# A change to a kernel

A Trainium2 kernel in raw Bass. Each change is traced through the code before it is run; then its result is given, and at the end why.

## The inputs

From the reference program:

~~~python
D_MODEL = 1024
BATCH = 1
SEQ = 512
DEPTH = 1
GRID_W = 64
PLE_DIM = 256
ATT_HEADS = 8
ATT_KV_HEADS = 2
HEAD_DIM = 128
Q_BLOCK = 128
ROPE_THETA = 10000.0
DN_HEADS = 8
DN_DK = 128
DN_DV = 128
CONV_K = 5
CHUNK = 64
EPS = 1e-6
ATT_W = ATT_HEADS * HEAD_DIM
KV_W = ATT_KV_HEADS * HEAD_DIM
DN_KW = DN_HEADS * DN_DK
DN_VW = DN_HEADS * DN_DV
IN_SIZES = (ATT_W, KV_W, KV_W, ATT_W,
            DN_KW, DN_KW, DN_VW, 2 * DN_HEADS, 2 * DN_HEADS, DN_VW,
            D_MODEL, D_MODEL)
IN_W = ATT_W + 2 * KV_W + ATT_W + 2 * DN_KW + DN_VW + 4 * DN_HEADS + DN_VW + 2 * D_MODEL
DEPTH_2 = 2
N_MIXERS = 2
SB_HEADS = 16
SB_HEAD_DIM = D_MODEL // SB_HEADS
DIFF_HEADS = 8
DIFF_HEAD_DIM = D_MODEL // (2 * DIFF_HEADS)
DIFF_V_DIM = 2 * DIFF_HEAD_DIM
ROPE_THETA_2 = 500000.0
ROT_DIM = DIFF_HEAD_DIM // 4
D_FF = -(-8 * D_MODEL // (3 * 256)) * 256
NEG_INF = -1e30
N_SB = (DEPTH_2 + 1) // 2
N_DIFF = DEPTH_2 // 2
_drawn_inputs = setup_inputs
def setup_inputs(seed=0):
    out = dict(first_inputs(seed))
    for name, value in second_inputs(seed + 1).items():
        if name != "x":
            out[name + "_2"] = value
    return out
def setup_inputs(seed=0):
    import zlib
    import numpy as np
    out = dict(_drawn_inputs(seed))
    spreads = {}
    factors = {'q_norm': 8.0,
     'k_norm': 8.0,
     'dn_norm': 3.491,
     'norm_post': 3.733,
     'ple_norm': 4.334,
     'attn_norm_2': 4.256,
     'q_norm_2': 8.0,
     'k_norm_2': 8.0,
     'lambda_q1_2': 4.366,
     'lambda_k1_2': 3.401,
     'lambda_q2_2': 3.251,
     'lambda_k2_2': 8.0,
     'sub_norm_2': 146.119,
     'ffn_norm_2': 4.393}
    for name, (base, spread) in spreads.items():
        noise = np.random.default_rng([zlib.crc32(name.encode()), seed]).standard_normal(out[name].shape)
        drawn = base * np.exp(spread * noise) if base else spread * noise
        out[name] = __import__('jax').numpy.asarray(drawn.astype(out[name].dtype))
    for name, factor in factors.items():
        out[name] = (out[name] * factor).astype(out[name].dtype)
    return out
~~~

## The kernel

This version passes the check below. Parts that the changes do not touch are left out, as marked.

~~~python
import math
from contextlib import ExitStack
import numpy as np
import concourse.bass as bass
from concourse import mybir
F32 = mybir.dt.float32
F32R = mybir.dt.float32r
BF16 = mybir.dt.bfloat16
I32 = mybir.dt.int32
ALU = mybir.AluOpType
ACT = mybir.ActivationFunctionType
AX_X = mybir.AxisListType.X
S = 512
# ... lines 14 to 39 left out
PE_B, DV_B, AC_B, PO_B = 0.86, 0.69, 0.62, 1.25
PE_S2 = 0.46
PE_S, DV_S, AC_S, PO_S = 0.21, 0.34, 0.3, 0.6
MUL, MUL_H = 0.228, 0.117
# ... lines 44 to 50 stand in the diff
MARGIN_1 = 0.0
PRIORITY = {"tail": -2, "deca": -4, "silu": -3, "egat": -3, "att": -2, "conv": -1, "con2": -1, "scan": 0, "out": 1, "prep": 2, "rows": 2, "gate": 3, "load": 4, "halv": 4,
            "rope": 5}
# ... lines 54 to 57 left out
        self.kind, self.key, self.n = kind, key, n
# ... lines 59 to 61 left out
class Slots:
    def __init__(self, n):
        self.held, self.before, self.i = [False] * n, [None] * n, -1
    def ready(self):
        return not all(self.held)
    def take(self):
        n = len(self.held)
        i = next(j % n for j in range(self.i + 1, self.i + 1 + n) if not self.held[j % n])
        self.i, self.held[i] = i, True
        return i, self.before[i]
    def give(self, i, by):
        self.held[i], self.before[i] = False, by
# ... lines 74 to 79 left out
    def take(self):
        i = min((i for i, h in enumerate(self.held) if not h), key=lambda i: self.free_at[i])
        self.held[i] = True
        b = self.ids[i]
        self.order.uses[b] += 1
        self.order.fills[b] += self.told
        u = Use(b, self.order.uses[b], self.order.fills[b])
        u.slot, u.t, u.home = i, self.free_at[i], self
        return u
    def give(self, u):
        self.held[u.slot] = False
        self.free_at[u.slot] = self.order.bank_free[u.b] = self.order.now
class Operand:
    def __init__(self, sem, hi, lo):
        self.sem, self.hi, self.lo = sem, hi, lo
# ... lines 95 to 97 left out
        self.steps, self.at, self.count = [], {}, {}
# ... lines 99 to 104 left out
    def behind(self, *steps):
        self.now = max([self.now] + [s.t for s in steps if s])
    def due(self, t):
        return self.forced or t <= self.clock["PE"] - self.margin
    def add(self, kind, *key, cost=(), after=0.0, u=None):
        n = self.count[kind] = self.count.get(kind, 0) + 1
        st = Step(kind, key, n)
        self.steps.append(st)
        self.at[(kind,) + key] = st
        t = max(self.now, after)
        if u:
            st.u, t = u, max(t, u.t)
        if cost and cost[0][0] == "PE" and self.aside != (kind not in ONE_PASS):
            self.aside = not self.aside
            self.clock["PE"] += CHANGE
        for q, c in cost:
            t = self.clock[q] = max(self.clock[q], t + (HOP if cost[0][0] != "PE" or t > self.now else 0.0)) + c
            if q == "PE" and kind[:3] == "lv_":
                t += TAIL_32
        self.now = st.t = t
        return st
# ... lines 126 to 162 left out
        while any(self.lanes[k][0] for k in (names or list(self.lanes)) if k in self.lanes):
# ... lines 164 to 177 left out
    def flush(self, keep=0):
        while len(self.later) > keep:
            self.later.pop(0)()
def arrange(o, n_pairs):
# ... lines 182 to 227 left out
    def gemm_of(op, order, dones, banks=main):
        o.until(lambda: banks.ready(len(dones)))
        us = [banks.take() for _ in dones]
# ... lines 231 to 240 left out
    def gemm_half(op, where, first, half_done=None, banks=(main, main)):
# ... lines 242 to 246 left out
        for h in range(2):
            if h == 0 or half_done:
                o.until(lambda: banks[h].ready(2))
                us = [banks[h].take() for _ in range(2)]
# ... lines 251 to 305 left out
    def banked(kind, *key, cost, hold=False, bank=None):
        u = (bank or ring).take()
        st = o.add(kind, *key, cost=cost, u=u)
        if not hold:
            (bank or ring).give(u)
        return st
    o.main("start")
    raw_h, k_uses = Operand("u_lo", "u_h", "u_l"), []
    for a in range(4):
        o.clock["AC"] = max(o.clock["AC"], 6.0 + 2.1 * a)
        split(0, [a])
        for k in (2 * a, 2 * a + 1):
            st = o.main("u_x", k, cost=[("AC", AC_B), ("DV", DV_B)])
            raw_h.ready[k], raw_h.t[k] = ("u_lo", st.n), st.t
# ... lines 320 to 326 stand in the diff
        tmp.taken, old = tmp.take()
        o.behind(old)
        st = o.add("ar_in", key, cost=[("AC", AC_B)] * 3, after=u.t)
        st.u, st.old = u, old
        t_in, turned = o.now, o.add("ar_dma", key, cost=[("DMA", 4.0)])
        tmp.n += 1
        turned.u, turned.done = u, ("ar_dma1" if key == "k1" else "ar_dma", 32 * tmp.n)
        o.now = t_in
    def rope_lane(key, u):
        tmp = k1_tmp if key == "k1" else rope_tmp
# ... lines 337 to 342 left out
        i, turned = tmp.taken, o.at["ar_dma", key]
        o.behind(o.at["ar_in", key])
        yield "DV"
        o.add("ar_lo", key, cost=[("DV", DV_B)])
        yield "PE"
        while not ring.ready():
            yield "PE"
        banked("ar_ss", key, cost=[("PE", PE_S2), ("AC", AC_B), ("AC", AC_B)])
        o.behind(turned)
# ... lines 352 to 366 stand in the diff
            if key[0] == "k":
                k_uses.append(u)
            o.spawn("rope1" if key == "k1" else "rope", rope_lane(key, u))
# ... lines 370 to 372 left out
    us = [kbanks.take(), kbanks.take()]
    for k in range(KT):
        for u in us:
# ... lines 376 to 378 left out
    for u, key in zip(us, ("k0", "k1")):
# ... lines 380 to 439 left out
    def decay_lane():
# ... lines 441 to 456 left out
        t_row = o.now
        for d in range(2):
            o.now = t_row
# ... lines 460 to 473 stand in the diff
            while not ring.ready((qb > 0) + (qb < 4)):
                yield hint
            if qb > 1:
                while not uo and (("gate_cum",) not in o.at or not obank_att.ready()):
                    yield hint
                uo = uo or obank_att.take()
                o.behind(o.at["at_t", hd, qb - 2])
                o.add("at_o", hd, qb - 2, cost=[("PE", 0.9)], u=uo)
            t = max(o.now, o.at["at_n", hd, qb - 1].t) if qb else o.now
            if qb:
# ... lines 484 to 491 stand in the diff
                yield "DV"
                o.add("at_n", hd, qb, cost=[("DV", 0.15), ("DV", 0.5)])
        o.behind(o.at["at_t", hd, 3])
# ... lines 495 to 501 stand in the diff
        st = o.add("at_m", hd, cost=[("DV", DV_B)])
        st.u, st.i = uo, o.at["az_out", hd].i
        ua_outs[st.i] += 1
        st.out_n = ua_outs[st.i]
        obank_att.give(uo)
        ua_slots.give(st.i, st)
    def silu_lane(kind, hd, u, i, old):
        for j in range(3):
            yield "AC"
            st = o.add(kind + "_sig", hd, j, cost=[("AC", AC_B)], after=u.t)
            st.u, st.i, st.old = u, i, old
        yield "DV"
        st = o.add(kind + "_out", hd, cost=[("DV", DV_B)])
        st.u, st.i = u, i
# ... lines 516 to 531 left out
        hd, what = i % 8, "qkv"[i // 8]
# ... lines 533 to 548 left out
        st = o.add("cv_act", i, cost=[("DV", DV_B)])
        st.ia, st.ip, st.lane, st.lane_n = ia, ip, lane, sigs[lane]
# ... lines 551 to 570 left out
        st = o.add("cv_sq", i, cost=[("AC", AC_B), ("AC", AC_B)])
        st.ia, st.ip, st.ih, st.h_old = ia, ip, ih, h_old
        yield "DV"
        st = o.add("cv_lo", i, cost=[("DV", DV_B)])
        st.ip, st.ih = ip, ih
# ... lines 576 to 582 left out
        st = banked("cv_r", i, cost=[("PE", PE_S2), ("AC", AC_B), ("AC", AC_B)])
        st.ip, st.ih = ip, ih
        sq_hi.give(ih, st)
        yield "DV"
        st = o.add("cv_n", i, cost=[("DV", DV_B)])
        st.ia, st.ip, st.hd, st.what = ia, ip, hd, what
        st.keep = kept[hd] if what == "k" else None
# ... lines 590 to 617 left out
    def prep_lane(hd):
# ... lines 619 to 622 left out
        _, w_old = work.take()
        ikeep, k_old = kept[hd]
        o.behind(w_old, o.at["cv_n", hd], o.at["cv_n", 8 + hd])
        def add(kind, *key, cost, ring_=True, hold=False):
            st = banked(kind, *key, cost=cost, hold=hold) if ring_ else o.add(kind, *key, cost=cost)
            st.hd, st.keep, st.k_old, st.w_old, st.ib = hd, ikeep, k_old, w_old, decays[hd]
            return st
# ... lines 630 to 640 left out
        st = add("pr_kk", hd, cost=[("PE", 1.7), ("DV", 2 * DV_B), ("DV", 8 * DV_S)], hold=True)
        st.u2 = ring.take()
# ... lines 643 to 665 left out
        st = add("lv_p2", hd, cost=[("PE", 0.64), ("DV", 1.65)], hold=True)
        st.u2 = ring.take()
# ... lines 668 to 676 left out
        st = add("lv_q2", hd, cost=[("PE", 0.61), ("DV", 0.82)])
# ... lines 678 to 686 left out
        def add(kind, s, cost, banked_=True):
            st = banked(kind, hd, s, cost=cost, bank=scan_bank) if banked_ else o.add(kind, hd, s, cost=cost)
            st.hd, st.s, st.keep, st.ou = hd, s, ikeep, ou
            return st
# ... lines 691 to 717 left out
        st = o.add("on_a", hd, cost=[("AC", AC_B)] * 3)
        st.u = ou
# ... lines 720 to 726 left out
        st = banked("on_b", hd, cost=[("PE", PE_S2), ("AC", AC_B), ("AC", AC_B), ("DV", DV_B), ("DV", DV_B)])
        dz_slots.give(hd % 2, st)
    early = Slots(1)
    def early_lane(m, u):
# ... lines 731 to 733 left out
        _, old = early.take()
# ... lines 735 to 748 left out
    for hd in range(8):
# ... lines 750 to 785 left out
        for which in ("ya", "yd"):
# ... lines 787 to 808 left out
        st = o.add("re_hi", which, k, cost=[("AC", AC_B)])
        st.i, st.ld = ld.i, ld
        yield "DV"
        st = o.add("re_lo", which, k, cost=[("DV", DV_B)])
        st.i = ld.i
# ... lines 814 to 843 left out
    for which in ("att", "dn"):
# ... lines 845 to 877 left out
        st = o.main("sq", name, k, cost=[("AC", AC_B)])
        st.src, st.k, st.name, st.first, st.i, st.adder = src, k, name, n == 0, n % 2, None
        st.old, st.last = s["free"][n % 2], s["add"] or ("sq", st.n)
# ... lines 881 to 889 left out
        st = o.main("rstd", name, cost=[("PE", PE_B), ("AC", AC_B), ("AC", AC_B)])
        st.u, st.name, st.last, st.tail = banks.take(), name, sums[name]["add"], sums[name]["tail"]
# ... lines 892 to 947 left out
        st = o.main("fd", name, k, cost=[("AC", AC_B)])
        st.k, st.name = k, name
# ... lines 950 to 958 left out
        st = o.add("z_sig", m, half, cost=[("AC", AC_H)] * 3, after=u.t)
        st.u, st.i, st.old = u, i, old
        u.home.give(u)
        yield
        st = o.add("z_out", m, half, cost=[("DV", DV_H)])
        st.i = i
        yield
        st = o.add("sq", "z", m, half, cost=[("AC", AC_H)])
        st.src, st.k, st.name, st.first, st.i, st.adder = "y", m, "z", False, j, None
        st.old = sums["z"]["free"][j]
    def z_scale(half):
        st = o.add("rstd", "z", half, cost=[("PE", 3 * PE_H), ("AC", AC_H), ("AC", AC_H)])
        st.u, st.name, st.last = ones_bank.take(), "z", sums["z"]["add"]
        st.tail = [o.at["sq", "z", m, half] for m in (6, 7)]
# ... lines 973 to 1024 left out
        while not all(key in o.at for key in ready):
# ... lines 1026 to 1030 left out
        st = o.add("os_lo", name, k, cost=[("DV", DV_B)])
# ... lines 1032 to 1101 left out
    qk, sp, wt, hi = Slots(3), Slots(3), Slots(2), Slots(2)
# ... lines 1103 to 1105 left out
        while m not in qk_of:
# ... lines 1107 to 1138 left out
    acc, factors = {"n": 0}, Slots(4)
    def stick_back(m):
        while m not in qk_of:
            yield
        for kb in range(4):
# ... lines 1144 to 1183 left out
            uo = obs.take()
# ... lines 1185 to 1202 left out
    for m in range(KT):
# ... lines 1204 to 1220 left out
        if m == 0:
            us = gemm_half(h1, lambda j, k: 2 * k + j, 6, None, (Banks(o, [side[1], side[3]]),))
# ... lines 1223 to 1236 left out
        for _ in range(12):
# ... lines 1238 to 1249 left out
    qk, rope_tmp, turns = Slots(3), Slots(2), [0, 0]
# ... lines 1251 to 1259 left out
        st = o.add("br_in", which, m, cost=[("DV", DV_B), ("AC", AC_B)], after=u.t)
        st.u, st.which, st.old, st.i = u, which, t_old, i
# ... lines 1262 to 1275 left out
        st = o.add("br_out", which, m, cost=[("DV", DV_B), ("DV", DV_B)])
        st.which, st.iqk, st.old, st.i = which, iqk, old, i
# ... lines 1278 to 1285 left out
        for qb in range(4):
# ... lines 1287 to 1298 left out
    def mix_lane(m, qb, ip, iat, at_old, iqk):
# ... lines 1300 to 1302 left out
        st = o.add("df_p", m, qb, cost=[("DV", 0.15), ("DV", 0.15), ("DV", 0.15 + 0.3 * f), ("DV", 0.15 + 0.54 * f)])
        st.ip = ip
# ... lines 1305 to 1308 left out
        st = banked("df_t", m, qb, cost=[("PE", 0.11 * (qb + 1)), (engine, 0.2 + 0.5 * f)])
        st.ip, st.iat, st.old = ip, iat, at_old
# ... lines 1311 to 1317 left out
        _, on_old = on_slot.take()
        o.behind(on_old)
        yield "AC PE"
        st = banked("df_o", m, cost=[("PE", 2.2), ("AC", AC_B), ("AC", AC_B)], bank=obk)
        st.iat, st.old = iat, on_old
# ... lines 1323 to 1328 left out
        st = o.add("df_out", m, cost=[("DV", DV_B)])
# ... lines 1330 to 1333 left out
        behind = [("df_out", m)] + [("br_out", "k", 7)] * (m > 2) + [("v_out", 1, 3, 3)] * (m == 7)
# ... lines 1335 to 1339 left out
        for which in "qk":
# ... lines 1341 to 1350 left out
def build(nc, wstream, wba, consts, vecs, cossin, pos, xT, pT, outT):
# ... lines 1352 to 1354 left out
    steps, at = order.steps, order.at
    ctx = ExitStack()
    with ctx:
# ... lines 1358 to 1360 left out
        def sem(name):
            if name not in named:
                named[name] = ctx.enter_context(nc.semaphore(name))
            return named[name]
        filled = [sem(f"filled{b}") for b in range(8)]
# ... lines 1366 to 1368 left out
        with nc.sbuf_tensor("x", [128, KT, S], F32) as x:
# ... lines 1370 to 1374 left out
        with nc.sbuf_tensor("arena", [128, NA, S], F32) as arena:
            pass
        arena_r = sb("arena_r", [128, NA, S], F32R)
        with nc.sbuf_tensor("pad", [128, 2, S], F32) as pad:
            pass
        pad_r = sb("pad_r", [128, 2, S], F32R)
        with nc.sbuf_tensor("GS", [128, 2, S], F32) as GS:
            pass
        GS_r = sb("GS_r", [128, 2, S], F32R)
        with nc.sbuf_tensor("on_t", [128, 2, S], F32) as on_t:
            pass
        on_r = sb("on_r", [128, 2, S], F32R)
        with nc.sbuf_tensor("rv", [128, 2, 2, 128], F32) as rv:
            pass
        rv_r = sb("rv_r", [128, S], F32R)
        with nc.sbuf_tensor("st", [128, 2, 2, 128], F32) as st:
# ... lines 1391 to 1403 left out
        psum = [ps[:, i, :] for i in range(8)]
# ... lines 1405 to 1408 left out
        def A(i, n=None):
            return arena[:, i, :] if n is None else arena[:, i:i + n, :]
        def R(i):
            return arena_r[:, i, :]
# ... lines 1413 to 1435 left out
        def wide(i, n):
            return arena[:, i:i + n, :].rearrange("p a b -> p (a b)").rearrange("p (t n) -> p t n", t=4)
# ... lines 1438 to 1441 left out
        HI = {"hh": [hh[:, k, :] for k in range(KT)], "hl": [hl[:, k, :] for k in range(KT)]}
        for name, first, n in (("ya_h", 0, 8), ("ya_l", 18, 8), ("yd_h", 9, 8), ("mix_h", 0, 8),
                               ("mix_l", 27, 8), ("p_h", 20, 2), ("p_l", 22, 2), ("f_h", 0, 11), ("f_l", 11, 11)):
            HI[name] = [R(first + k) for k in range(n)]
        HI["u_h"] = [R(i) for i in (0, 1, 2, 5, 6, 7, 8, 9)]
        HI["u_l"] = [R(i) for i in (10, 11, 14, 15, 16, 17, 18, 19)]
        sq_acc, sq_tmp, h_rs, h_tmp, k_in = A(22), (A(23), A(24), A(20), A(26)), A(25), (A(20), A(26)), (A(23), A(24))
        HI["yd_l"] = [R(17)] + [R(35 + k) for k in range(6)] + [R(8)]
        HI["oa_h"] = [pad_r[:, 0, :], pad_r[:, 1, :], on_r[:, 0, :], on_r[:, 1, :]] + [R(34 + k) for k in range(4)]
# ... lines 1451 to 1463 stand in the diff
        pad_of, on_o, on_e = [pad[:, 0, :], pad[:, 1, :], X[2], X[4]], A(39), on_t[:, 0, :]
        pad_lo, on_lo, on_hi = [pad_r[:, 0, :], pad_r[:, 1, :], x_r[:, 2, :], x_r[:, 4, :]], on_r[:, 0, :], R(47)
        cv_hi, ar_parts, k1_parts = [R(45), R(46)], (R(44), R(35)), (R(43), R(32))
        def ar_halves(name):
            return k1_parts if name == "k1" else ar_parts
        er_of = [on_t[:, 0, :], on_t[:, 1, :]]
        gate_of = {"att": [X[k] for k in (7, 4, 2, 1, 6, 5, 3, 0)], "dn": [A(27 + k) for k in range(KT)]}
        stage_of = {"ya": [A(26), A(35), A(36)], "yd": [A(26), on_t[:, 0, :], on_t[:, 1, :]]}
        pin, y_, e_ = A(18, 2), [A(9 + i) for i in range(8)], [A(i) for i in range(8)]
        z_of = [A(38), A(39)]
        SQ = {"y": (A(35), [A(36), A(37)], A(40)), "z": (A(35), [A(36), A(37)], A(40)),
# ... lines 1475 to 1484 left out
        qk2_of = [(A(16), A(17)), (A(18), A(19)), (A(23), A(24))]
        br_tmp = [(A(20), A(21), A(22)), (pad[:, 0, :], pad[:, 1, :], on_t[:, 0, :])]
        pp_of, at_of = [A(25, 2), A(27, 2)], [A(29, 4), A(33, 4)]
        f_sl, f_pr = [A(22), A(23)], [A(24), A(25)]
        qw = cols(1)
        gcol, beta, neg_eg, edec, graw = (cols(64) for _ in range(5))
        gt0, gt1 = cols(64), cols(64)
        eglast, alog = cols(64), cols(16)
        mx, sm, ri = cols(16), cols(16), cols(16)
# ... lines 1494 to 1500 stand in the diff
            return ap.rearrange("p (d c) n -> p d c n", d=2)
        def level_mask(s):
# ... lines 1503 to 1505 left out
        Q32 = [slice(32 * q, 32 * q + 32) for q in range(4)]
# ... lines 1507 to 1510 left out
        def halves64(d):
            return (slice(0, 64), slice(64, 128)) if d == 0 else (slice(64, 128), slice(0, 64))
        r2_count = {}
        for q in steps:
            if q.kind == "r2":
# ... lines 1516 to 1521 stand in the diff
            u = at["ar_in", name].u
            return drained[u.b], u.n
# ... lines 1524 to 1532 left out
            def wait_ge(self, s, n):
                if self.seen.get(id(s), 0) < n:
                    self.seen[id(s)] = n
                    self.engine.wait_ge(s, n)
        def sync(sp):
# ... lines 1538 to 1547 left out
            sp.dma_start(A(36, 2), cossin).then_inc(sem("ld_rest"), 16)
            for q in steps:
# ... lines 1550 to 1557 left out
                elif q.kind == "ar_dma":
                    sp.wait_ge(*ar_in_done(q.key[0]))
                    t_, r_ = tmp_of.get(q.key[0], ar_tmp)[0:2]
                    turn_sem = sem(at["ar_dma", q.key[0]].done[0])
                    sp.dma_start(r_[0:128:2, :], t_[1:128:2, :]).then_inc(turn_sem, 16)
                    sp.dma_start(r_[1:128:2, :], t_[0:128:2, :]).then_inc(turn_sem, 16)
                elif q.kind == "br_dma":
                    sp.wait_ge(drained[q.u.b], q.u.n)
                    t_, r_ = br_tmp[q.i][0], br_tmp[q.i][2]
                    turn_sem = sem(q.done[0])
                    for r in (0, 64):
                        sp.dma_start(r_[r:r + 8, :], t_[r + 8:r + 16, :]).then_inc(turn_sem, 16)
                        sp.dma_start(r_[r + 8:r + 16, :], t_[r:r + 8, :]).then_inc(turn_sem, 16)
# ... lines 1571 to 1591 left out
                        sp.wait_ge(sem("pr_d"), w)
# ... lines 1593 to 1595 left out
                elif q.kind == "on_b":
                    hd = q.key[0]
                    sp.wait_ge(sem("on_b"), q.n)
                    sp.dma_start(spill2[:, hd, :], on_o).then_inc(sem("on_out"), 16)
                elif q.kind == "re_ld":
                    which, k = q.key
                    if q.n == 1:
                        sp.wait_ge(sem("ar_out"), 10)
                        sp.wait_ge(sem("on_b"), 7)
# ... lines 1605 to 1620 left out
                elif q.kind == "trig_load":
                    u = at["xo", "ffn0", 1, 7].u
                    sp.wait_ge(drained[u.b], u.n)
                    sp.dma_start(A(32).bitcast(I32), pos).then_inc(sem("ld_pos"), 16)
# ... lines 1625 to 1630 left out
        def tensor(pe):
            w = Waits(pe)
            def mm(out, lhsT, rhs, start, stop):
                return pe.matmul(out, lhsT, rhs, start=start, stop=stop, skip_group_check=True)
# ... lines 1635 to 1637 left out
            for q in steps:
                kind = q.kind
                if kind == "mul":
# ... lines 1641 to 1651 left out
                    hi, lo = HI[q.op.hi][k][:, t], HI[q.op.lo][k][:, t]
# ... lines 1653 to 1656 left out
                    elif q.tell:
                        mm(o, spl[:, s, 1, c], hi, False, True).then_inc(filled[u.b], 1)
                    elif q.pair_mark:
                        mm(o, spl[:, s, 1, c], hi, False, False).then_inc(sem("pairs"), 1)
                    else:
                        mm(o, spl[:, s, 1, c], hi, False, q.last)
                elif kind == "tok":
# ... lines 1664 to 1674 left out
                    for k in (2 * q.q, 2 * q.q + 1):
                        hi, lo = HI[q.op.hi][k], HI[q.op.lo][k]
# ... lines 1677 to 1690 left out
                elif kind == "ar_ss":
# ... lines 1692 to 1695 left out
                    hi, lo = ar_halves(q.key[0])
                    mm(psum[u.b][:, :], ones_r[:, :], hi, True, False)
                    mm(psum[u.b][:, :], ones_r[:, :], lo, False, True).then_inc(filled[u.b], 1)
# ... lines 1699 to 1733 left out
                elif kind == "at_s":
                    hd, qb = q.key
                    u = q.u
# ... lines 1737 to 1745 stand in the diff
                        w.wait_ge(drained[u.b], u.n - 1)
                    w.wait_ge(sem("at_p"), at[("at_n",) + q.key].n)
                    for kb in range(4):
                        c = slice(kb * 128, kb * 128 + 128)
# ... lines 1750 to 1801 left out
                    w.wait_ge(sem("lv_t"), 5 * hd + s)
# ... lines 1803 to 1823 left out
                    w.wait_ge(sem("lv_t"), 5 * q.hd + 5)
# ... lines 1825 to 1829 left out
                elif kind == "lv_p2":
# ... lines 1831 to 1843 left out
                    for c in range(4):
                        for d in range(2):
                            _, ds = pairs32(d)[d]
# ... lines 1847 to 1916 left out
                    w.wait_ge(sem("pr_b"), hd + 1)
# ... lines 1918 to 1954 left out
                elif kind == "rs_col":
                    u, rs = q.u, SQ[f"attn{q.key[0]}"][2]
# ... lines 1957 to 2066 left out
        def vector(dve):
            w = Waits(dve)
            tt, ts, stt = dve.tensor_tensor, dve.tensor_scalar, dve.scalar_tensor_tensor
            def full(u):
                w.wait_ge(filled[u.b], u.f)
# ... lines 2072 to 2079 left out
            for q in steps:
# ... lines 2081 to 2094 left out
                elif kind == "u_x":
                    k = q.key[0]
                    w.wait_ge(sem("u_hi"), k + 1)
                    stt(out=HI["u_l"][k], in0=X[k], scalar=V("norm_pre", k), in1=HI["u_h"][k].bitcast(F32), op0=ALU.mult,
                        op1=ALU.subtract).then_inc(sem("u_lo"), 1)
# ... lines 2100 to 2106 left out
                elif kind == "h_low":
                    k = q.key[0]
                    w.wait_ge(sem("h_hi"), k + 1)
                    tt(hl[:, k, :], h_tmp[k % 2], hh[:, k, :].bitcast(F32), ALU.subtract).then_inc(sem("h_lo"), 1)
# ... lines 2111 to 2114 left out
                elif kind == "h_set":
# ... lines 2116 to 2126 left out
                    tt(wb_lo, wb_raw, wb_hi.bitcast(F32), ALU.subtract).then_inc(sem("setup"), 1)
                elif kind == "ar_lo":
                    hi, lo = ar_halves(q.key[0])
                    w.wait_ge(*ar_in_done(q.key[0]))
                    tt(lo, tmp_of.get(q.key[0], ar_tmp)[2], hi.bitcast(F32), ALU.subtract).then_inc(sem("ar_lo"), 1)
                elif kind == "cv_lo":
                    w.wait_ge(sem("cv_sq"), at["cv_sq", q.key[0]].n)
                    tt(pad_lo[q.ip], pad_of[q.ip], cv_hi[q.ih].bitcast(F32), ALU.subtract).then_inc(sem("cv_lo"), 1)
                elif kind == "on_lo":
                    empty(at["on_a", q.key[0]].u)
                    tt(on_lo, on_e, on_hi.bitcast(F32), ALU.subtract).then_inc(sem("on_lo"), 1)
                elif kind == "ar_rot":
                    done, r_ = at["ar_dma", q.key[0]].done, tmp_of.get(q.key[0], ar_tmp)[1]
                    w.wait_ge(sem(done[0]), done[1])
                    tt(r_, r_, sinA, ALU.mult).then_inc(sem("ar_sin"), 1)
                elif kind == "ar_out":
                    name = q.key[0]
                    t_, r_, rs = tmp_of.get(name, ar_tmp)
# ... lines 2145 to 2156 stand in the diff
                elif kind == "gate_act":
                    u = at["gate_tr",].u
                    da = psum[u.b][:, 0:128].rearrange("p (t n) -> p t n", t=4)[:, :, 16:32]
# ... lines 2160 to 2174 left out
                elif kind == "gate_cum":
# ... lines 2176 to 2180 left out
                    tt(edec, bank[:, 128:192], gcol, ALU.subtract).then_inc(drained[q.u.b], 1)
# ... lines 2182 to 2198 left out
                elif kind in ("az_out", "dz_out"):
                    dst = (ua if kind == "az_out" else dz_of)[q.i]
                    w.wait_ge(sem(kind[:2] + "_sig"), 3 * q.n)
                    tt(dst, psum[q.u.b][:, :], dst, ALU.mult).then_inc(drained[q.u.b], 1)
# ... lines 2203 to 2217 left out
                elif kind == "cv_n":
                    hd = q.hd
                    w.wait_ge(sem("cv_rs"), q.n)
                    if q.what == "q":
                        dst, scale = q_tile[hd % 2], 128.0 ** -0.5
# ... lines 2223 to 2225 left out
                    else:
                        (ik, old), scale = q.keep, 1.0
                        dst = keep_of[ik]["k"]
# ... lines 2229 to 2253 left out
                    dve.transpose(flat(hT), flat(hX)).then_inc(sem("lv_t"), 1)
                elif kind == "lv_x":
                    full(q.u)
                    tt(hX, hX, n32(psum[q.u.b][:, 0:256]), ALU.subtract).then_inc(drained[q.u.b], 1)
                    empty(q.u)
                    dve.transpose(flat(hT), flat(hX)).then_inc(sem("lv_t"), 1)
# ... lines 2260 to 2262 left out
                    w.wait_ge(sem("lv_t"), 5 * q.hd + 5)
# ... lines 2264 to 2266 left out
                elif kind == "lv_p2":
# ... lines 2268 to 2275 left out
                    for d in range(2):
                        _, ds = pairs32(d)[d]
# ... lines 2278 to 2316 left out
                    tt(o_, o_, dz_of[q.key[0] % 2], ALU.mult).then_inc(sem("on_b"), 1)
# ... lines 2318 to 2354 left out
                elif kind == "sq" and q.adder == "sq_dve":
                    acc, tmp, _ = SQ[q.name]
# ... lines 2357 to 2423 left out
                elif kind == "st_a":
                    m, kb = q.key
                    n, acc = S - 128 * kb, o8[m][:, 128 * kb:S]
# ... lines 2427 to 2463 left out
                elif kind == "trig_b":
                    i, j = q.key
                    kq, dst, quarter = ((A(34), sin2, 0.0), (A(35), cos2, 0.25))[i]
# ... lines 2467 to 2520 left out
                elif kind == "br_rot":
                    done, r_ = at[("br_dma",) + q.key].done, br_tmp[q.i][2]
# ... lines 2523 to 2526 left out
                elif kind == "br_out":
                    t_, rs, r_ = br_tmp[q.i]
                    w.wait_ge(sem("br_cos"), at[("br_rot",) + q.key].n)
                    w.wait_ge(rope.sem, rope.n)
                    tt(t_, t_, r_, ALU.add).then_inc(rope.sem, rope.up())
# ... lines 2532 to 2535 left out
                    tt(qk2_of[q.iqk][q.which == "k"], t_, rs, ALU.mult).then_inc(sem("br_out"), 1)
# ... lines 2537 to 2569 left out
        def scalar(act):
# ... lines 2571 to 2573 left out
            def copy(out, in_):
                return act.activation(out, in_, ACT.Copy)
            def full(u):
                w.wait_ge(filled[u.b], u.f)
# ... lines 2578 to 2613 left out
            for q in steps:
                kind = q.kind
                if kind == "w_hi":
# ... lines 2617 to 2626 left out
                    copy(spl[:, p % 2, 0, c], raw[:, p % 2, c]).then_inc(sem("w_hi"), 1)
# ... lines 2628 to 2640 left out
                elif kind == "h_cp":
                    u = at["h_col",].u
                    full(u)
                    copy(rs_col, psum[u.b][:, 0:4]).then_inc(drained[u.b], 1)
                elif kind == "h_x":
                    k = q.key[0]
                    w.wait_ge(sem("norm_mul"), k + 1)
                    copy(hh[:, k, :], h_tmp[k % 2]).then_inc(sem("h_hi"), 1)
# ... lines 2649 to 2654 left out
                elif kind == "ar_in" and q.key[0][0] == "k":
                    i = int(q.key[0][1])
                    empty(q.u)
                    if q.old:
                        w.wait_ge(sem("ar_out"), q.old.n)
                    t_, r_, rs = tmp_of.get(q.key[0], ar_tmp)
                    f(rs, k_in[i], ACT.Square)
                    f(ar_halves(q.key[0])[0], k_in[i], ACT.Square)
                    f(t_, k_in[i], ACT.Identity, scale=V("k_norm")).then_inc(sem("ar_in"), 1)
                elif kind == "ar_in":
                    t_, r_, rs = ar_tmp
                    name = q.key[0]
                    full(q.u)
                    if q.old:
                        w.wait_ge(sem("ar_out"), q.old.n)
                    if q.n == 3:
                        w.wait_ge(sem("setup"), 3)
                    f(rs, psum[q.u.b][:, :], ACT.Square)
                    f(ar_halves(name)[0], psum[q.u.b][:, :], ACT.Square)
# ... lines 2674 to 2679 stand in the diff
                    full(u)
                    f(g3(beta), db, ACT.Exp, scale=-1.0).then_inc(sem("gate_act"), 1)
                    empty(u)
# ... lines 2683 to 2696 left out
                elif kind == "at_t":
                    full(q.u)
                    copy(att_pt, psum[q.u.b][:, :].rearrange("p (k q) -> p k q", k=4)).then_inc(drained[q.u.b], 1)
                elif kind in ("az_sig", "dz_sig"):
# ... lines 2701 to 2705 left out
                    if j == 0 and q.old and kind == "dz_sig":
                        w.wait_ge(sem("on_b"), q.old.n)
                    sigmoid_step(j, out, psum[q.u.b][:, :] if j == 0 else out, kind, q.n)
                elif kind == "cv_in":
# ... lines 2710 to 2712 left out
                    copy(pad_of[q.ip], psum[q.u.b][:, :]).then_inc(drained[q.u.b], 1)
# ... lines 2714 to 2734 left out
                elif kind in ("tr_k", "tr_v"):
# ... lines 2736 to 2739 left out
                    copy(keep_of[ik]["kt" if kind == "tr_k" else "v"], psum[q.u.b][:, :]).then_inc(drained[q.u.b], 1)
                elif kind == "pr_a":
# ... lines 2742 to 2745 left out
                    f(G_of[d], GS[:, d, :], ACT.Exp).then_inc(sem("pr_eg"), 1)
                elif kind == "pr_e":
                    hd, d = q.key
                    w.wait_ge(sem("pr_d"), at["pr_g", hd, d].n)
# ... lines 2750 to 2755 left out
                elif kind == "pr_b":
# ... lines 2757 to 2759 left out
                    i.then_inc(sem("pr_b"), 1)
                elif kind == "lv_m":
                    full(q.u)
                    copy(hM, n32(psum[q.u.b][:, 0:256])).then_inc(drained[q.u.b], 1)
# ... lines 2764 to 2766 left out
                    w.wait_ge(sem("lv_t"), 5 * q.hd + 5)
# ... lines 2768 to 2770 left out
                elif kind == "lv_p1":
                    full(q.u)
                    copy(hM[:, 0:4, :], n32(psum[q.u.b][:, 0:128])).then_inc(drained[q.u.b], 1)
                elif kind == "lv_q1":
                    full(q.u)
                    copy(M64, n64(psum[q.u.b][:, 0:256])).then_inc(drained[q.u.b], 1)
# ... lines 2777 to 2798 left out
                elif kind == "os_hi":
# ... lines 2800 to 2808 left out
                    copy(HI[name + "_h"][k], o8[k]).then_inc(sem("os_hi"), 1)
                elif kind == "re_hi":
# ... lines 2811 to 2818 left out
                    copy(HI[which + "_h"][k], stage_of[which][q.i]).then_inc(sem("re_hi"), 1)
# ... lines 2820 to 2842 left out
                elif kind == "yd_out":
                    m = q.key[0]
                    w.wait_ge(sem("yd_add"), m + 1)
                    copy(HI["mix_h"][m], gate_of["att"][m]).then_inc(sem("mix_hi"), 1)
                elif kind == "sq":
                    acc, tmp, _ = SQ[q.name]
# ... lines 2849 to 2868 left out
                elif kind == "rs_col":
                    full(q.u)
                    copy(rs_col, psum[q.u.b][:, 0:4]).then_inc(drained[q.u.b], 1)
                elif kind == "p_hi":
                    k = q.key[0]
                    w.wait_ge(sem("ld_p"), 16)
                    copy(HI["p_h"][k], pin[:, k, :]).then_inc(sem("p_hi"), 1)
                elif kind == "e_out":
                    full(q.u)
                    copy(e_[q.key[0]], psum[q.u.b][:, :]).then_inc(drained[q.u.b], 1)
                elif kind == "r1_hi":
                    k = q.key[0]
                    w.wait_ge(sem("r1"), k + 1)
                    copy(hh[:, k, :], X[k]).then_inc(sem("r1_hi"), 1)
# ... lines 2883 to 2909 left out
                elif kind == "st_h":
# ... lines 2911 to 2914 left out
                    copy(sp_hi[q.ih][0][:, 0:n], sp_of[isp][:, 0, 0:n]).then_inc(sem("st_hi"), 1)
                elif kind == "st_f":
                    n = S - 128 * q.key[1]
                    full(q.u)
                    if q.old:
                        w.wait_ge(sem("st_acc"), q.old.acc)
# ... lines 2921 to 2930 left out
                elif kind == "f_u":
# ... lines 2932 to 2934 left out
                    copy(HI["f_h"][q.k], f_pr[q.i]).then_inc(sem("f_hi"), 1)
# ... lines 2936 to 2976 left out
        def gpsimd(po):
# ... lines 2978 to 2983 left out
            for q in steps:
                kind = q.kind
                if kind == "ar_rot":
                    done, t_ = at["ar_dma", q.key[0]].done, tmp_of.get(q.key[0], ar_tmp)[0]
                    w.wait_ge(sem(done[0]), done[1])
                    tt(t_, t_, cosA, ALU.mult).then_inc(sem("ar_cos"), 1)
# ... lines 2990 to 2998 stand in the diff
                elif kind == "pr_q":
                    hd, d = q.key
                    e0, LG = (d * 8 + hd) * 4, G_of[d]
# ... lines 3002 to 3006 left out
                    tt(keep_of[q.keep][f"qe{d}"], q_tile[hd % 2], LG, ALU.mult).then_inc(sem("pr_qe"), 1)
                elif kind == "lv_0":
                    w.wait_ge(sem("pr_b"), q.n)
# ... lines 3010 to 3014 left out
                        w.wait_ge(sem("lv_t"), 5 * hd + 1)
# ... lines 3016 to 3036 left out
                elif kind == "sq" and q.adder == "sq_pool":
                    acc, tmp, _ = SQ[q.name]
                    w.wait_ge(sem("sq"), q.n)
                    w.wait_ge(sem(q.last[0]), q.last[1])
                    tt(acc, acc, tmp[q.i], ALU.add).then_inc(sem("sq_pool"), 1)
# ... lines 3042 to 3047 left out
                elif kind == "br_rot":
# ... lines 3049 to 3053 left out
                    t_ = br_tmp[q.i][0]
                    tt(t_, t_, cos2 if q.key[0] == "q" else cosk, ALU.mult).then_inc(sem("br_cos"), 1)
# ... lines 3056 to 3111 left out
    for hd in range(8):
# ... lines 3113 to 3159 left out
    for name, key in (("q_norm", "q_norm"), ("k_norm", "k_norm"), ("dn_norm", "dn_norm"), ("sub_norm", "sub_norm_2")):
# ... lines 3161 to 3197 left out
~~~

## The check

Each version is built for the chip and then run in the instruction-level simulator with its race detector on. The run must end, and the outputs must be finite and agree with the reference within bounds. A version can fail by a data race, a semaphore race, a deadlock, NaN or inf, wrong values, a read of memory that it has not written, or a refusal by the build. The simulator fills memory that was never written with NaN and refuses most reads of bytes that still belong to an earlier tile. The race detector takes semaphore waits and drains, with what follows from them, as order. Queue order serves between TensorE's matmuls and transposes, except in the row-tile case below; on another engine it does not order a compute instruction's write after an earlier compute instruction's read, whatever the distance. It also counts as data races, when nothing orders them, two engines on one PSUM bank and 32-partition quadrant, reads included; two matmuls from different row tiles of one tiling mode into one bank and quadrant; and two Pool instructions in which different Q7 cores both read or both write the same 16 partitions, the cores being counted from each operand's start partition. A wait on an engine's compute instruction covers its earlier compute instructions. Most reads of SBUF or PSUM bytes last written under another tensor's name are refused, padding included.

## Change 1, to the kernel above

~~~diff
--- before.py
+++ after.py
@@ -44,7 +44,7 @@
 PE_H, DV_H, AC_H = 0.44, 0.41, 0.37
 HOP = 0.08
 CHANGE = 0.088
-ONE_PASS = ("mul", "tok", "ar_ss", "cv_r", "on_b", "st_w", "st_t")
+ONE_PASS = ("mul", "tok", "ar_ss", "at_s", "cv_r", "on_b", "st_w", "st_t")
 TAIL_32 = 0.4
 MARGIN = 0.0
 SLACK = 1.0
@@ -320,7 +320,7 @@
         for k in range(2 * a - 4, 2 * a - 2):
             if k >= 0:
                 o.main("norm_sq", k, cost=[("AC", AC_B), ("DV", DV_B)])
-    rope_tmp, k1_tmp, q_slots = Slots(1), Slots(1), Slots(2)
+    rope_tmp, k1_tmp, q_slots = Slots(1), Slots(1), Slots(1)
     rope_tmp.n = k1_tmp.n = 0
     def rope_in(key, u):
         tmp = k1_tmp if key == "k1" else rope_tmp
@@ -352,15 +352,17 @@
         yield "DV"
         o.add("ar_rot", key, cost=[("DV", DV_B), ("PO", PO_B)])
         yield "DV"
-        iq, q_old = None, None
+        o.add("ar_out", key, cost=[("DV", DV_B), ("DV", DV_B)])
+        yield "AC"
+        q_old = None
         if key[0] == "q":
             while not q_slots.ready():
-                yield "DV"
-            iq, q_old = q_slots.take()
+                yield "AC"
+            _, q_old = q_slots.take()
             o.behind(q_old)
-        st = o.add("ar_out", key, cost=[("DV", DV_B), ("DV", DV_B)])
-        st.iq, st.q_old = iq, q_old
-        tmp.give(i, st)
+        o.add("ar_hi", key, cost=[("AC", AC_B)]).q_old = q_old
+        yield "DV"
+        tmp.give(i, o.add("ar_low", key, cost=[("DV", DV_B)]))
     def a_rope(key):
         def done(u):
             u.t = o.clock["PE"]
@@ -460,14 +462,14 @@
             o.add("g_ld", 0, d, cost=[("DMA", 3.0)])
     o.spawn("decay", decay_lane())
     ua_slots, dz_slots = Slots(2), Slots(2)
-    keep, work, acc, pads, decs, sq_hi = Slots(2), Slots(1), Slots(2), Slots(4), Slots(2), Slots(2)
+    keep, work, acc, pads, decs, sq_hi = Slots(2), Slots(1), Slots(2), Slots(4), Slots(1), Slots(2)
     kept, scan_last, ua_outs = {}, {}, [0, 0]
     taps, sigs = {"cv_kq": 0, "cv_v": 0}, {"cv_kq": 0, "cv_v": 0}
     def att_lane(hd):
-        while ("ar_out", f"q{hd}") not in o.at:
+        while ("ar_low", f"q{hd}") not in o.at:
             yield
-        o.behind(o.at["ar_out", f"q{hd}"])
-        iq, uo = o.at["ar_out", f"q{hd}"].iq, None
+        o.behind(o.at["ar_low", f"q{hd}"])
+        uo = None
         for qb in range(5):
             hint = "AC DV PE"
             yield hint
@@ -484,8 +486,8 @@
                 banked("at_t", hd, qb - 1, cost=[("PE", 0.45), ("AC", AC_B)])
                 o.now = t
             if qb < 4:
-                st = banked("at_s", hd, qb, cost=[("PE", PE_B), ("DV", DV_B)], hold=True)
-                st.iq, us = iq, st.u
+                st = banked("at_s", hd, qb, cost=[("PE", 3 * MUL), ("DV", DV_B)], hold=True)
+                us = st.u
                 yield "AC"
                 o.add("at_e", hd, qb, cost=[("AC", AC_B)]).u = us
                 ring.give(us)
@@ -495,7 +497,7 @@
         yield "PE"
         o.add("at_o", hd, 3, cost=[("PE", 0.9)], u=uo)
         yield "DV"
-        q_slots.give(iq, o.at["at_s", hd, 3])
+        q_slots.give(0, o.at["at_s", hd, 3])
         while ("az_out", hd) not in o.at:
             yield "DV"
         o.behind(o.at["az_out", hd])
@@ -1451,13 +1453,14 @@
         HI["ob_h"] = [GS_r[:, 0, :], GS_r[:, 1, :], rv_r[:, :]] + [R(i) for i in (20, 21, 22)] + [pad_r[:, 0, :], HI["hh"][7]]
         for name in ("oa", "ob"):
             HI[name + "_l"] = [R(8 + k) for k in range(KT)]
-        kT, vtok, q_of, ar_tmp = [A(27), A(28)], wide(29, 2), [A(31), A(32)], (A(33), A(34), A(35))
+        k_split, q_split = [(R(41), R(27)), (R(42), R(28))], (R(31), R(32))
+        vtok, ar_tmp = wide(29, 2), (A(33), A(34), A(35))
         tmp_of = {"k1": (on_t[:, 1, :], A(22), A(32))}
         cosA, sinA = A(36), A(37)
         att_p, att_pt, ua = X[0], X[3].rearrange("p (k q) -> p k q", k=4), X[5:7]
         keep_of = [{n: A(9 * i + j) for j, n in enumerate(("k", "v", "kt", "X0", "X1", "AT0", "AT1", "qe0", "qe1"))}
                    for i in range(2)]
-        B_of, G_of, TM = [[A(18), A(19)], [A(41), A(42)]], [A(20), on_t[:, 1, :]], A(21)
+        B_of, G_of, TM = [[A(18), A(19)]], [A(20), on_t[:, 1, :]], A(21)
         TA, M64 = n64(TM[:, 0:256]), n64(TM[:, 256:512])
         (hB, hM), (hC0, hC1), (hT, hX) = ((n32(A(i)[:, 0:256]), n32(A(i)[:, 256:512])) for i in (22, 23, 24))
         hC, q_tile, acc_of, dz_of = (hC0, hC1), [A(25), A(43)], [A(38), X[1]], [A(26), A(40)]
@@ -1494,7 +1497,7 @@
         rs_col, l1, l2 = cols(4), cols(1), cols(1)
         q2w, subw, turn_q, turn_k = cols(1), cols(1), cols(1), cols(1)
         X01 = [A(9 * i + 3, 2).rearrange("p d (c n) -> p d c n", c=4) for i in range(2)]
-        B01 = [A(i, 2).rearrange("p d (c n) -> p d c n", c=4) for i in (18, 41)]
+        B01 = [A(i, 2).rearrange("p d (c n) -> p d c n", c=4) for i in (18,)]
         def two(u, n):
             return ps[:, u.b:u.b + 2, 0:n]
         def dc32(ap):
@@ -1516,6 +1519,13 @@
                 r2_count[q.key] = 1 + sum(1 for k, _ in r2_count if k % 2 == q.key[0] % 2)
         def hcols(h):
             return slice(0, S) if h is None else slice(256 * h, 256 * h + 256)
+        rs_count, n_rs = {}, 0
+        for q in steps:
+            if q.kind in ("ar_ss", "ar_hi"):
+                n_rs += 1
+                rs_count[(q.kind,) + q.key] = n_rs
+        def split_of(name):
+            return q_split if name[0] == "q" else k_split[int(name[1])]
         def ar_in_done(name):
             if name[0] == "k":
                 return sem("ar_in"), int(name[1]) + 1
@@ -1737,9 +1747,11 @@
                     if u.n > 1:
                         w.wait_ge(drained[u.b], u.n - 1)
                     if qb == 0:
-                        w.wait_ge(sem("ar_out"), at["ar_out", f"q{hd}"].n)
-                    mm(psum[u.b][:, :], q_of[q.iq][:, qb * 128:qb * 128 + 128], kT[hd // 4], True, True) \
-                        .then_inc(filled[u.b], 1)
+                        w.wait_ge(sem("ar_out"), max(at["ar_low", c].n for c in (f"q{hd}", f"k{hd // 4}")))
+                    c, (k_hi, k_lo) = slice(qb * 128, qb * 128 + 128), k_split[hd // 4]
+                    mm(psum[u.b][:, :], q_split[0][:, c], k_hi, True, False)
+                    mm(psum[u.b][:, :], q_split[0][:, c], k_lo, False, False)
+                    mm(psum[u.b][:, :], q_split[1][:, c], k_hi, False, True).then_inc(filled[u.b], 1)
                 elif kind == "at_t":
                     u = q.u
                     if u.n > 1:
@@ -2145,12 +2157,14 @@
                     w.wait_ge(sem("ar_cos"), at["ar_rot", name].n)
                     w.wait_ge(sem("ar_sin"), at["ar_rot", name].n)
                     tt(t_, t_, r_, ALU.add).then_inc(sem("ar_sum"), 1)
-                    w.wait_ge(sem("ar_sum"), q.n)
-                    w.wait_ge(sem("ar_rs"), at["ar_ss", name].n)
-                    if q.q_old:
-                        full(q.q_old.u)
-                    dst = q_of[q.iq] if name[0] == "q" else kT[int(name[1])]
-                    tt(dst, t_, rs, ALU.mult).then_inc(sem("ar_out"), 1)
+                    w.wait_ge(sem("ar_sum"), 2 * q.n - 1)
+                    w.wait_ge(sem("ar_rs"), rs_count["ar_ss", name])
+                    tt(r_, t_, rs, ALU.mult).then_inc(sem("ar_sum"), 1)
+                elif kind == "ar_low":
+                    name = q.key[0]
+                    hi, lo = split_of(name)
+                    w.wait_ge(sem("ar_rs"), rs_count["ar_hi", name])
+                    tt(lo, tmp_of.get(name, ar_tmp)[1], hi.bitcast(F32), ALU.subtract).then_inc(sem("ar_out"), 1)
                 elif kind == "gate_mm":
                     full(q.u)
                     tt(A(40)[0:32, :], psum[q.u.b][0:32, :], h_rs[0:32, :], ALU.mult).then_inc(drained[q.u.b], 1)
@@ -2674,6 +2688,12 @@
                     f(t_, psum[q.u.b][:, :], ACT.Identity, scale=qw).then_inc(drained[q.u.b], 1)
                 elif kind == "ar_ss":
                     rstd_of(q.u, tmp_of.get(q.key[0], ar_tmp)[2], 128).then_inc(sem("ar_rs"), 1)
+                elif kind == "ar_hi":
+                    name = q.key[0]
+                    w.wait_ge(sem("ar_sum"), 2 * at["ar_out", name].n)
+                    if q.q_old:
+                        full(q.q_old.u)
+                    copy(split_of(name)[0], tmp_of.get(name, ar_tmp)[1]).then_inc(sem("ar_rs"), 1)
                 elif kind == "gate_act":
                     u = at["gate_tr",].u
                     db = psum[u.b][:, 0:128].rearrange("p (t n) -> p t n", t=4)[:, :, 0:16]
@@ -2990,9 +3010,9 @@
                 elif kind == "pr_g":
                     hd, d = q.key
                     w.wait_ge(sem(f"g_ld{d}"), 16 * (hd + 1))
-                    if hd > 1:
-                        w.wait_ge(sem("pr_b"), hd - 1)
-                        t = at["lv_q2", hd - 2].u
+                    if hd:
+                        w.wait_ge(sem("pr_b"), hd)
+                        t = at["lv_q2", hd - 1].u
                         w.wait_ge(drained[t.b], t.n)
                     tt(g4(B_of[q.ib][d]), g4(GS[:, d, :]), bc4(C["off_u" if d == 0 else "off_l"]), ALU.add) \
                         .then_inc(sem("pr_d"), 1)
~~~

### Trace

1. The hunks, in order.
 - `ONE_PASS` gains `at_s`; this affects only the modelled clocks and so the order.
 - `q_slots` goes from 2 slots to 1.
 - The rope lane: `ar_out` is followed by new steps `ar_hi` (ACT) and `ar_low` (DVE); `tmp` is given at `ar_low`.
 - `decs` goes from 2 to 1.
 - `att_lane` keys on `ar_low`; `iq` is gone; `at_s` costs three passes; slot 0 is given.
 - Buffers: K becomes R(41)/R(27) and R(42)/R(28), Q becomes R(31)/R(32); `B_of` loses A(41), A(42), and `B01` loses its second entry.
 - `rs_count` and `split_of` are added.
 - TensorE `at_s` becomes three F32R matmuls in one bank.
 - DVE `ar_out` writes `r_`, increments `ar_sum` twice; `ar_low` increments `ar_out`.
 - ACT `ar_hi` increments `ar_rs`.
 - Pool `pr_g` waits on head hd-1.

2. `ar_sum` counts. Each `ar_out` step increments at the add and at the multiply. First step (n=1): add makes 1, wait `2 * q.n - 1` = 1, multiply makes 2; `ar_hi` waits `2 * at["ar_out", name].n` = 2. Fifth: 9, then 10. Last, n=10: 19, then 20. `q.n` is the count in list order, and the DVE walks that list, so the numbers hold for any mix of k0, k1 and q. Only the DVE increments it in the printed lines. The multiply overwrites `r_`, which the add read; the wait on the add orders that.

3. `ar_rs` counts. Two kinds increment it, `ar_ss` and `ar_hi`, both on ACT. Could a wait for one be met by the other? `rs_count` numbers both kinds together in list order, and ACT runs that list; ScalarE is strict FIFO per the Trainium skill's PSUM page. For k0 and k1 overlapping, ss k0, ss k1, hi k0, hi k1 give 1, 2, 3, 4. Each wait names the exact total, from one engine. The key `(q.kind,) + q.key` is `("ar_ss", name)`, as the readers spell it. It closes.

4. `ar_out` semaphore. Its increment now sits in `ar_low`, ten in all (k0, k1, q0 to q7). `re_ld` waits 10: reachable. `ar_in` waits `q.old.n`, where `old` comes from `tmp.give(i, o.add("ar_low", ...))`, so n is an `ar_low` count: consistent. Since `ar_in` waits for it before its final increment and `ar_dma` waits `ar_in_done`, the next turn into `r_` follows both readers of `r_`: `ar_low` directly, and `ar_hi` because `ar_low` waited on it.

5. Q buffers. Heads 0, 1, ..., 7 all use R(31), R(32). For q1, `ar_hi` has `q_old` = `at_s` (0, 3); ACT does `full(q.q_old.u)`, the filled count of the last matmul of that group. Matmuls complete in program order, so all three reads of each of the four query blocks are finished. Then `ar_hi` writes R(31); `ar_low` waits on `ar_hi` and writes R(32). For q0, `q_old` is None; step 6 covers it.

6. R(32) is also k1's: `tmp_of["k1"]` has rs = A(32) and `k1_parts` has lo = R(32). q0 used to go elsewhere, since slot 0 was A(31). Can q0's `ar_low` overwrite k1's reciprocal root? q0 needs the shared `rope_tmp`, which k0 holds until its own `ar_low`, while k1 has its own tmp and lane "rope1" beside it. k1's `ar_out` should precede in the list, though the order is computed, not printed. Given that, the DVE write needs more than queue order after the DVE read of A(32): `ar_low` q0 waits on `ar_hi` q0, which waited on `ar_sum` of q0's `ar_out`, and a wait covers the engine's earlier instructions, k1's multiply among them. The TensorE read of R(32) in k1's `ar_ss` is behind ACT's fill wait and `ar_rs`. The remaining risk is only that k1 is scheduled extremely late.

7. Names. `ar_hi` and `ar_low` write `arena_r`; `at_s` reads `arena_r`, and `hi.bitcast(F32)` keeps that handle. Both read `r_`: A(34) or, for k1, A(22), last written by `ar_out` under `arena`. No read crosses names. `vtok` at 29, 30 is untouched.

8. K buffers. R(41), R(42) are written in `ar_hi` k0 and k1. Visible other uses of 41 and 42 were only `B_of[1]` and `B01`, both removed. Neighbours are 43 (`q_tile`, k1 parts), 44, 45, 46, 47 and 40; none overlaps. Whether an omitted line places something else at 41 or 42 before attention ends is left out. The low halves sit at 27 and 28, the old `kT`, with the same last reader `at_s`.

9. A(22) after k1: it is now also read by `ar_hi` and `ar_low`. The next printed users are `hB`, `hM` in the level work, far later; `lv_0` waits `pr_b`, an ACT increment later than `ar_hi`, and `lv_0` needs head 0's k, whose DVE `cv_n` follows. The full chain is in omitted lines, but it rests on DVE work far past k1's rope.

10. TensorE `at_s`. Flags are start on the first, then False/False, then stop with the only increment: one fill per use, as before. The first clears the bank's bits, the others add, as the Trainium skill's PSUM page describes. All operands are F32R on 128 partitions, N = 512, one bank; the dropped lo times lo term is small. Waits at qb 0: `max(at["ar_low", c].n)` over q and k. For hd 0, k0 is earlier; for hd 4 k1 is. Later blocks follow in the queue. The generator's `c` is local, and the later assignment sets the slice.

11. Decay slots. With one slot, `decays[hd]` is 0, so `B_of[q.ib]` and `B01` stay in range. hd 1: waits `pr_b` 1, then the `lv_q2` bank of head 0. hd 7: `pr_b` 7, `lv_q2` of head 6. Before, reuse of a slot waited on exactly this pair for hd-2, the slot's previous owner; the owner is now hd-1. Could `lv_q2` of hd-1 lie after `pr_g` hd in the list, giving a hang? That turns on where `decs.give` stands, which is left out. The old wait on the previous owner's `lv_q2` needs the give behind it, and the same code then puts it behind here.

12. Slots and the build. q1 holds `rope_tmp` until head 0 gives `q_slots`, after `at_o` 3. Head 0 needs `gate_cum` before its first `at_o`. If the main line blocks on q2's rope before the gate work, the scheduler stalls; the order of those gemms is left out. The give precedes the `az_out` wait, so that does not close a loop. At run time every wait that the change adds or alters names an earlier list step or its own.

13. New `ar_hi` operands: ACT copy SBUF to SBUF, F32 to F32R, as other splits use; `ar_low` is a DVE subtract from partition 0 on both inputs, so no quadrant mismatch. `.q_old` is set on every `ar_hi`.

14. Weighing. Counts, reuse waits, names and flags all close. The riskiest new access is q0's low half on R(32) after k1's use, closed by `w.wait_ge(sem("ar_sum"), 2 * at["ar_out", name].n)` ahead of `ar_hi`. What remains is possible only: a scheduling stall, or an unseen user of 41 and 42. The forecast is a pass.

Verdict before the run: it passes the check (chance of passing: 77 in 100).

### Result

The version passed the check.

## Why change 1 passed

A near version failed with a data race:

~~~text
RaceCondition: Single-core race (core 0)
READ(arena) without proper synchronization with prior op WRITE(arena) which is Pool instruction #28, but this READ is only synchronized with Pool instructions through #25.
Prior Instruction I-22074 :  PL TensorTensor wait:S[g_ld0]>=32 out=[dt.float32@arena_set+9216:[[24576, 128], [1, 512]]] in=[dt.float32@GS_set:[[1024, 128], [1, 512]], dt.float32@cst_set+1152:[[1792, 128], [0, 4], [1, 128]]] op=AluOpType.add  update:S[pr_d]++1
[cut]
~~~

From that version to this one:

~~~diff
--- before.py
+++ after.py
@@ -3011,7 +3011,7 @@
                     hd, d = q.key
                     w.wait_ge(sem(f"g_ld{d}"), 16 * (hd + 1))
-                    if hd > 1:
-                        w.wait_ge(sem("pr_b"), hd - 1)
-                        t = at["lv_q2", hd - 2].u
+                    if hd:
+                        w.wait_ge(sem("pr_b"), hd)
+                        t = at["lv_q2", hd - 1].u
                         w.wait_ge(drained[t.b], t.n)
                     tt(g4(B_of[q.ib][d]), g4(GS[:, d, :]), bc4(C["off_u" if d == 0 else "off_l"]), ALU.add) \
~~~

The near version broke at the reuse of the decay buffer. `decs` fell to `Slots(1)` and `B_of` to `[[A(18), A(19)]]`, so each head now overwrites what the head before it used. In `pr_g` the guard is `if hd:`, with `w.wait_ge(sem("pr_b"), hd)` and the drain of `at["lv_q2", hd - 1].u`. TensorE's `w.wait_ge(sem("pr_b"), hd + 1)` shows one `pr_b` increment per head, so the value hd means that the `pr_b` step of head hd-1 is done; the drain wait covers that head's `lv_q2`.

The near version kept `if hd > 1:` and `hd - 2`. The message's write waits `S[g_ld0]>=32`, which is 16 * (1 + 1), so head 1, d = 0. Its output offset 9216 is 18 * 512, which is `A(18)`. That write had no reuse wait at all. The reading instruction is not printed; it is likely one of head 0's remaining readers of `A(18)`, which had synchronized with Pool only through #25, before write #28.

The original kernel was safe with `hd - 2` because two slots put heads 0 and 1 in different buffers. The rule, from the message and the code: a write into a reused slot must be ordered against the accesses of the slot's previous owner.

The trace in hindsight. The forecast was right. Step 11 decided it: with one slot the previous owner is hd-1, and its values (head 1 waits `pr_b` 1, head 7 waits `pr_b` 7) recount correctly. Step 14 ranked R(32) as riskiest, while the near run broke on the buffer of step 11. Steps 6, 8, 9, 11 and 12 rested partly on left-out lines: the computed order around k1, other users of 41 and 42, the chain to `lv_0`, the place of `decs.give`, and the gemm order. The pass settles these in the simulator for this schedule; a chip was not run.

To carry over. When a change reduces the slots of a rotating buffer, recount which owner each reuse wait names and from which index its guard starts: going from two slots to one moves the previous owner from hd-2 to hd-1 and makes head 1 need the wait.
